# A change to a kernel

A Trainium2 kernel in raw Bass. Each change is traced through the code before it is run; then its result is given, and at the end why.

## The inputs

From the reference program:

~~~python
D_MODEL = 1024
BATCH = 1
SEQ = 1024
DEPTH = 1
D_MIX = D_MODEL
RET_WIDTH = D_MIX // 2
RET_HEADS = 4
RET_HEAD_DIM = RET_WIDTH // RET_HEADS
RET_CHUNK = 128
ROPE_BASE = 10000.0
SSM_WIDTH = D_MIX - RET_WIDTH
SSM_GROUP = 16
SSM_GROUPS = SSM_WIDTH // SSM_GROUP
SSM_STATE = 64
DT_MIN = 1e-3
DT_MAX = 1e-1
D_FF = 4 * D_MODEL
NORM_EPS = 1e-6
IN_COLS = 4 * RET_WIDTH + SSM_WIDTH
_first_inputs = first_inputs
CTX_LEN = 256
GRID_W = 64
D_SSM = D_MODEL
SSM_HEADDIM = 64
SSM_HEADS = D_SSM // SSM_HEADDIM
SSM_GROUPS_2 = 2
D_STATE = 128
D_CONV = 5
CHUNK = 128
D_POOL = D_MODEL
POOL_WINDOWS = (2, 4, 8, 16)
POOL_GROUP = D_POOL // len(POOL_WINDOWS)
D_MIX_2 = D_SSM + D_POOL
D_XBC = D_SSM + 2 * SSM_GROUPS_2 * D_STATE
D_IN_PROJ = D_SSM + D_XBC + 2 * SSM_HEADS + D_POOL
D_FF_2 = 4 * D_MODEL
EPS = 1e-6
IN_SPLITS = (D_SSM, D_SSM + D_XBC, D_SSM + D_XBC + 2 * SSM_HEADS)
_first_inputs_2 = second_inputs
_narrow_inputs = second_inputs
_drawn_inputs = setup_inputs
def setup_inputs(seed=0):
    out = dict(first_inputs(seed))
    for name, value in second_inputs(seed + 1).items():
        if name != "x":
            out[name + "_2"] = value
    return out
def setup_inputs(seed=0):
    import zlib
    import numpy as np
    out = dict(_drawn_inputs(seed))
    spreads = {}
    factors = {}
    for name, (base, spread) in spreads.items():
        noise = np.random.default_rng([zlib.crc32(name.encode()), seed]).standard_normal(out[name].shape)
        drawn = base * np.exp(spread * noise) if base else spread * noise
        out[name] = __import__('jax').numpy.asarray(drawn.astype(out[name].dtype))
    for name, factor in factors.items():
        out[name] = (out[name] * factor).astype(out[name].dtype)
    return out
~~~

## The kernel

This version passes the check below. Parts that the changes do not touch are left out, as marked.

~~~python
import math
from contextlib import ExitStack
import numpy as np
import concourse.bass as bass
from concourse import mybir
from concourse.alu_op_type import AluOpType as ALU
F32 = mybir.dt.float32
F32R = mybir.dt.float32r
I32 = mybir.dt.int32
ACT = mybir.ActivationFunctionType
P = 128
D_MODEL = 1024
SEQ = 1024
KT = D_MODEL // P
NC = SEQ // P
HALF = 512
LINE = 64
LOW_BYTES = 82304
EPS = 1e-6
HEADS = 4
HEAD_DIM = 128
GROUPS = 32
STATE = 64
GROUP_CH = 16
STEP = P // GROUP_CH
NBLK = SEQ // STEP
FT = 4
GPT = GROUPS // FT
GT = GPT // 2
D_FF = 4096
HID = 4
MLP_STEPS = D_FF // P // HID
NEXT_ORDER = [(half, kt) for half in range(2) for kt in range(HID)]
FIRST_ORDER = [(half, kt) for half in range(2) for kt in range(HID - 1)] + [(half, HID - 1) for half in range(2)]
CTX = 256
CC = CTX // P
TOK2 = CTX + SEQ
SSM_HEADS = 16
HDIM = 64
NGRP = 2
HPG = SSM_HEADS // NGRP
XBC_TILES = 12
TAPS = 5
GRID_W = 64
ROWS = SEQ // GRID_W
# ... lines 46 to 54 stand in the diff
PI2_B = float((np.float32(TWO_PI - 6.28125).view(np.uint32) & np.uint32(0xFFFFF000)).view(np.float32))
PI2_C = TWO_PI - PI2_A - PI2_B
PI_LOW = 3.1415925
VEC = {}
_at = 0
for _name, _n in (("mix_pre", KT), ("mix_post", KT), ("mlp_pre", KT), ("mlp_post", KT), ("gn", HEADS),
                  ("mix_pre2", KT), ("mix_post2", KT), ("mlp_pre2", KT), ("mlp_post2", KT),
                  ("ssm_norm", KT), ("pool_scale", KT), ("conv_w", XBC_TILES * TAPS),
                  ("conv_b", XBC_TILES), ("b_ada", 48), ("c", 2 * KT)):
    VEC[_name] = (_at, _at + _n)
    _at += _n
VEC_COLS = _at
PRM = {}
_at = 0
for _name, _n in (("lre", GT), ("lim", GT), ("ldt", GT), ("bre", GT * GROUP_CH), ("bim", GT * GROUP_CH),
                  ("cre", GT * GROUP_CH), ("cim", GT * GROUP_CH)):
    PRM[_name] = (_at, _at + _n)
    _at += _n
PRM_COLS = _at
HC_DECAY, HC_XI, HC_ZETA, HC_GAMMA = 0, P, 2 * P, 2 * P + 1
HC_COLS = 2 * P + 2
IDENT, CENTER, TRI_LE, TRI_GE, TRI_GT, TRI_LT = range(6)
P1_TILES = HEADS * 5
GLU_TILES = 4
P2_TILES = GLU_TILES + 2 * KT
STEP_TILES = 2 * HID
MLP_TILES = (MLP_STEPS + 2) * STEP_TILES
ADA_TILES = 48
XBC_END = P1_TILES + P2_TILES + MLP_TILES + XBC_TILES
UZ_END = XBC_END + 2 * KT
OUT2_END = UZ_END + 2 + 3 * KT
ALL_TILES = OUT2_END + MLP_TILES
class Chain:
    def __init__(self, eng, sem):
        self.eng, self.sem, self.base, self.n = eng, sem, 0, 0
    def link(self, ins):
        self.n += 1
        ins.then_inc(self.sem, 1)
# ... lines 93 to 110 left out
    at = [k.low_at]
# ... lines 112 to 116 left out
        sb.at, at[0] = at[0], at[0] + size
        return nc.alloc_sbuf_tensor_at(name + names, shape, dt, offset=sb.at)
    return sb
def open_kit(nc, ctx, d):
# ... lines 121 to 126 left out
    k.ps = ctx.enter_context(nc.psum_tensor("ps", [P, 8, HALF], F32))
# ... lines 128 to 146 left out
    k.pair_free = [sem("pair_free0"), sem("pair_free1")]
# ... lines 148 to 150 left out
def stream_load(sp, k, first, last):
    with sp.Fori(0, (last - first) // 2) as j:
        for s in range(2):
            n = first + 2 * j + s
            if first:
                sp.wait_ge(k.w_split, n - 1)
            else:
                sp.wait_ge(k.w_split, 2 * j)
            sp.dma_start(k.w_raw[:, s, :], k.wstream[bass.ds(n, 1), :, :].rearrange("a p c -> p (a c)"))\
              .then_inc(k.w_loaded[s], 16)
def stream_split(pool, k, first, last):
    for n in range(first, last):
        s = n % 2
        pool.wait_ge(k.w_loaded[s], (n // 2 + 1) * 16)
        if n >= 2:
            pool.wait_ge(k.tile_done, n - 1)
        pool.tensor_copy(k.w_hi[:, s, :], k.w_raw[:, s, :]).then_inc(k.w_high, 1)
        pool.wait_ge(k.w_high, n + 1)
        pool.tensor_tensor(k.w_lo[:, s, :], k.w_raw[:, s, :], k.w_hi[:, s, :].bitcast(F32),
                           ALU.subtract).then_inc(k.w_split, 1)
# ... lines 171 to 190 left out
def phase1(nc, k, d):
    with ExitStack() as ctx:
# ... lines 193 to 198 left out
        raw, swap, vT, yc = (nc.alloc_sbuf_tensor_at(n, [P, SEQ], F32, offset=sb.at + j * SEQ * 4)
                             for j, n in enumerate(("raw", "swap", "vT", "yc")))
# ... lines 201 to 241 left out
        JOB_AT = {job: n for n, job in enumerate(JOBS)}
        X = [k.ps[:, 4:6, :], k.ps[:, 6:8, :]]
        Xf = [x.rearrange("p a b -> p (a b)") for x in X]
# ... lines 245 to 252 left out
        def _(sp):
# ... lines 254 to 267 left out
            stream_load(sp, k, 2, P1_TILES + 2)
# ... lines 269 to 272 left out
            stream_load(sp, k, P1_TILES + 2, P1_TILES + 4)
# ... lines 274 to 278 left out
        def _(pool):
            pool.memset(k.zeros[:, :], 0.0).then_inc(k.zeroed, 1)
            pool.wait_ge(k.zeroed, 1)
            stream_split(pool, k, 0, 1)
            pool.wait_ge(h_split, KT - 2)
            stream_split(pool, k, 1, P1_TILES + 2)
        @block.tensor
        def _(pe):
            pe.wait_ge(k.w_split, 1)
            pe.wait_ge(ones_set, 2)
            for kt in range(KT):
# ... lines 290 to 295 left out
                for h in range(2):
                    g = (kt + 2 * h) % GROUPS_PE
                    ins = pe.matmul(X[0][32 * g:32 * (g + 1), h, :], k.mean_col[:, :].broadcast_to([P, 32]),
# ... lines 299 to 315 left out
            def transposes(i, j, sources):
                for c, src in enumerate(sources):
# ... lines 318 to 340 left out
            def centred(p):
                job(p, CENTRED)
                read(p, RET_Y)
                for h in range(2):
                    ins = pe.matmul(X[region(p, CENTRED)][:, h, :], k.mats[:, CENTER, :], raw[:, h * HALF:(h + 1) * HALF],
# ... lines 346 to 366 left out
            def kernel_rows(i):
                job(i, K_ROWS)
                pe.wait_ge(gg_ready, i + 1)
                x = X[region(i, K_ROWS)]
# ... lines 371 to 386 left out
            def step(i):
# ... lines 388 to 418 left out
                x = X[region(i, STATES)]
# ... lines 420 to 445 left out
                y_out = [X[region(i, SSM_Y)][:, g % 2, (g // 2) * P:(g // 2 + 1) * P] for g in range(GPT)]
# ... lines 447 to 468 left out
        def _(act):
# ... lines 470 to 529 left out
            def state_transposed(i):
                for j in (HT_RE, HT_IM):
                    job(i, j)
                    evacuate(i, j, hT[:, j - HT_RE, :, :].rearrange("p g s -> p (g s)"), src=X[region(i, j)][:, 0, :])
# ... lines 534 to 536 left out
            def step(i):
# ... lines 538 to 582 left out
                for h in range(2):
                    act.activation(u_blk[:, :].rearrange("p (t g c) -> p g t c", g=GPT, c=GROUP_CH)[:, h:GPT:2, :, :],
                                   X[x][:, h, :].rearrange("p (g t c) -> p g t c", t=STEP, c=GROUP_CH),
# ... lines 586 to 609 left out
        def _(dve):
# ... lines 611 to 745 left out
            def kernel_rows(i):
                job(i, K_ROWS)
                x = region(i, K_ROWS)
                dve.tensor_copy(k_rows[:, :, :].rearrange("p (g j) n -> p j g n", j=2),
                                X[x][0:GROUP_CH, :, :].rearrange("p j (g n) -> p j g n", n=P))\
# ... lines 751 to 768 left out
            def states(i):
# ... lines 770 to 772 left out
                xi = [X[x][:, r, :].rearrange("p (g n) -> p g n", n=NBLK) for r in range(2)]
# ... lines 774 to 1138 left out
def phase2(nc, ctx, k, d, w, turn):
# ... lines 1140 to 1143 left out
    X, Xf = aux(k)
# ... lines 1145 to 1150 left out
    def sync(sp):
        for h in range(2):
            sp.dma_start(w.x[:, :, half_of(h)], d.xT[:, :, half_of(h)]).then_inc(turn.x_loaded, 16)
        stream_load(sp, k, base + 4, base + P2_TILES + 4)
    def gpsimd(pool):
        stream_split(pool, k, base + 2, base + P2_TILES + 2)
    def tensor(pe):
        def centred():
            for h in range(2):
                ins = pe.matmul(X[1][:, h, :], k.mats[:, CENTER, :], raw[:, half_of(h)], start=True, stop=True)
# ... lines 1161 to 1173 left out
        for i in range(GLU_TILES):
# ... lines 1175 to 1177 left out
            tile_products(pe, k, q, g_hi, g_lo, [(X[0][:, h, :], half_of(h)) for h in range(2)], kts=HEADS)\
# ... lines 1179 to 1269 left out
def mlp_phase(nc, ctx, k, d, w, base, name, before, turn, ada=False, out=None, ahead=False):
# ... lines 1271 to 1279 left out
    X, Xf = aux(k)
    pair = [k.ps[:, 2 * q:2 * q + 2, :].rearrange("p a b -> p (a b)") for q in range(2)]
    steps, per = MLP_STEPS - 2, STEP_TILES
    last = base + MLP_TILES
# ... lines 1284 to 1304 left out
    def sync(sp):
        stream_load(sp, k, base + 4, min(last + 4, ALL_TILES))
# ... lines 1307 to 1311 left out
    def gpsimd(pool):
        stream_split(pool, k, base + 2, min(last + 2, ALL_TILES))
    def tensor(pe):
# ... lines 1315 to 1324 left out
        def modulation_rows(i):
            pe.wait_ge(s["ada_part"], i * ROUND_PARTS)
            pe.wait_ge(xs[0], i * (A + OUTS) + (X_BODY - A))
            for t in range(HID):
                ins = pe.matmul(X[0][32 * t:32 * (t + 1), 0, 0:3 * P], k.mean_col[:, :].broadcast_to([P, 32]),
                                ada_sum[:, t, :, :].rearrange("p m c -> p (m c)"), start=True, stop=True)
            ins.then_inc(rows_done, 1)
        def modulation_columns(i):
            pe.wait_ge(xs[0], i * (A + OUTS) + X_BODY)
            pe.wait_ge(xs[1], i * (A + OUTS) + (X_BODY - A))
            for m in range(3):
                ins = pe.transpose(X[1][:, 0, m * P:(m + 1) * P], ada_rows[:, m, :], k.mats[:, IDENT, :])
# ... lines 1337 to 1340 left out
        def half_step(first, h, other):
# ... lines 1342 to 1362 left out
            for t in range(HID):
# ... lines 1364 to 1368 left out
                second_layer(t, q, ([(k.ps[:, 2 * q + h, :], cols)], [(X[q][:, h, :], cols)]), g0,
# ... lines 1370 to 1376 left out
        def step(i, sums):
# ... lines 1378 to 1382 left out
            for t in range(HID):
# ... lines 1384 to 1387 left out
                second_layer(t, q, (both_halves(k, q),
                                    [(X[q][:, h, :], half_of(h)) for h in range(2)]), i * HID + 2 * HID)\
# ... lines 1390 to 1410 left out
    def scalar(act):
        def load(m, index):
            act.dma_start(ada_w[m % 2][:, :], d.ada_w[bass.ds(index, 1), :, :].rearrange("a p c -> p (a c)"))\
               .then_inc(ada_in[m % 2], 16)
        def rows_summed(i):
            act.wait_ge(rows_done, i)
            act.activation(ada_rows[:, :, :].rearrange("p m c -> p (m c)"), X[0][:, 0, 0:3 * P], ACT.Copy,
                           scale=float(D_MODEL)).then_inc(xs[0], 1)
        def columns_summed(i):
            act.wait_ge(ada_done, i)
            sums = X[1][:, 0, 0:3 * P].rearrange("p (m t c) -> p t m c", m=3, t=HID)
# ... lines 1422 to 1525 left out
    def vector(dve):
        ch = Chain(dve, s["chain"])
        tt = dve.tensor_tensor
        def half_step(first, h, other, own):
# ... lines 1530 to 1540 left out
            def take(t):
                q = t % 2
                dve.wait_ge(k.tile_done, n0 + HID + t + 1)
                if first:
                    dve.tensor_copy(w.mix[:, 2 * t, cols], k.ps[:, 2 * q + h, :]).then_inc(k.pair_free[q], 1)
                    dve.tensor_copy(w.mix[:, 2 * t + 1, cols], X[q][:, h, :]).then_inc(xs[q], 1)
                else:
                    tt(w.mix[:, 2 * t, cols], w.mix[:, 2 * t, cols], k.ps[:, 2 * q + h, :], ALU.add)\
                        .then_inc(k.pair_free[q], 1)
                    tt(w.mix[:, 2 * t + 1, cols], w.mix[:, 2 * t + 1, cols], X[q][:, h, :], ALU.add)\
# ... lines 1551 to 1670 left out
def phase4(nc, k, d, v):
    with ExitStack() as ctx:
# ... lines 1673 to 1705 left out
        def _(sp):
# ... lines 1707 to 1710 left out
            stream_load(sp, k, B0 + 4, XBC_END + 4)
        @block.gpsimd
        def _(pool):
            stream_split(pool, k, B0 + 2, XBC_END + 2)
        @block.tensor
        def _(pe):
# ... lines 1717 to 1745 left out
            def transposes(j, q, src, first):
                for m, cs in enumerate((range(0, 4), range(4, 8), range(8, 10))):
# ... lines 1748 to 1796 left out
            gemm(pe, k, XBC_END, 0, XBC_END // 2, v.a_hi, v.a_lo)
            pe.wait_ge(k.pair_free[1], XBC_END // 2)
# ... lines 1799 to 1812 left out
        def _(act):
# ... lines 1814 to 1839 left out
            def token_rows(j, q, cols):
                for m, (c0, c1) in enumerate(((0, 4), (4, 8), (8, 10))):
# ... lines 1842 to 1896 left out
        def _(dve):
# ... lines 1898 to 1952 left out
            def convolve(i, q, tap, bias, evacuated, cols=CONV_COLS):
                out = cv[:, q, 0:cols]
                dve.wait_ge(s["raw_ready"], i + 1)
                dve.wait_ge(k.pair_free[q], evacuated)
# ... lines 1957 to 2019 left out
            ts(v.x_rows[:, :], regions[1][:, 0:SEQ], kind[0], kind[1], ALU.mult, ALU.add).then_inc(s["chain"], 1)
            ts(v.l_rows[:, :], regions[1][:, 0:SEQ], kind[2], kind[0], ALU.mult, ALU.add).then_inc(s["chain"], 1)
            ch.n += 2
            dve.wait_ge(s["chain"], ch.base + ch.n)
def phase5(nc, k, d, v):
    with ExitStack() as ctx:
        def sb(n, shape, dt=F32):
            return ctx.enter_context(nc.sbuf_tensor(n, shape, dt))
        state, y_even, xw = (sb(n, [P, SEQ]) for n in ("state5", "y5", "xw5"))
        big = sb("big5", [P, 4, SEQ])
        pad = sb("pad5", [P, ROWS * (GRID_W + 2 * EDGE)])
        spare = v.tok[:, NC:ALL_C, :].rearrange("p a b -> p (a b)")
        state_f = v.bc[:, :, SEQ:TOK2]
        u_pad = big[:, 0:2, :].rearrange("p a (r c) -> p (a r) c", c=GRID_W)
        u_mid = u_pad[:, EDGE:EDGE + ROWS, :]
        back_tmp = big[:, 2, :]
        area = big[:, 3, :].rearrange("p (r c) -> p r c", r=ROWS)
        sums_r = spare[:, 0:(ROWS + 2 * EDGE) * GRID_W].rearrange("p (r c) -> p r c", c=GRID_W)
        sums_c = spare[:, 0:ROWS * (GRID_W + 2 * EDGE)].rearrange("p (r c) -> p r c", r=ROWS)
        c_pad = pad[:, :].rearrange("p (r c) -> p r c", r=ROWS)
        pooled = c_pad[:, :, EDGE:EDGE + GRID_W]
        cb = pad[:, SEQ:SEQ + NGRP * P].rearrange("p (g t) -> p g t", g=NGRP)
        y_odd = pad[:, 0:SEQ]
        moving = sb("moving5", [P, SSM_HEADS, P], F32R)
        y_of = [y_even[:, :], y_odd]
        ctx_values = [xw, y_even, big[:, 2, :], xw]
        stage = k.ada_w
        s = signals(nc, ctx, "p5", "chain xw_ready moving_ready d_done chosen e_ready w_ready cb_done cb_ready off_done fore_ready "
                                   "st_done state_ready diag_done y_ready y_back y_out0 y_out1 u_in0 u_in1 u_in2 u_in3 z_out d_out "
                                   "dhi dlo x_done x_free0 x_free1 cleared area_in pooled")
        x_free = [s["x_free0"], s["x_free1"]]
        y_out, u_in = [s["y_out0"], s["y_out1"]], [s[f"u_in{t}"] for t in range(SPLIT_EARLY)]
        QUADS = SSM_HEADS // QUAD
        direction = [k.ps[:, r, :].rearrange("p (h t) -> p h t", t=P) for r in range(2)]
        X, Xf = aux(k)
        pair = [k.ps[:, 2 * q:2 * q + 2, :].rearrange("p a b -> p (a b)") for q in range(2)]
        VAL = NGRP * P
        BWD_JOBS = 2
        after = v.consts[:, SC_FORE:SC_FORE + P].bitcast(I32)
# ... lines 2059 to 2067 stand in the diff
        def heads(ap):
            return ap.rearrange("p (h n) -> p h n", h=SSM_HEADS)
        def values(c):
            return heads(v.tok[:, c, VAL:VAL + D_MODEL])
        def per_head(buf, c, r, n=HDIM):
# ... lines 2073 to 2097 stand in the diff
                pool.wait_ge(y_out[q], 16 * NC // 2)
        @block.tensor
        def _(pe):
            def add_state(out, c, weighed=xw):
                for g in range(NGRP):
                    ins = pe.matmul(out[:, g, :], v.tok[:, c, g * P:(g + 1) * P], weighed[:, g * HALF:(g + 1) * HALF],
                                    start=True, stop=True)
                ins.then_inc(s["x_done"], 1)
            def ctx_states(first, cs):
                for m, c in enumerate(cs):
                    pe.wait_ge(s["xw_ready"], first + m + 1)
                    pe.wait_ge(x_free[m], first // 2)
                    add_state(X[m], c, ctx_values[first + m])
            def off(q, c):
                for g in range(NGRP):
                    ins = pe.matmul(X[q][:, g, :], v.bc[:, NGRP + g, c * P:(c + 1) * P], state[:, g * HALF:(g + 1) * HALF],
                                    start=True, stop=True)
                ins.then_inc(s["x_done"], 1)
            ctx_states(0, (NC, NC + 1))
            ctx_states(CC, (ALL_C - 1, ALL_C - 2))
            for i in range(NC):
                c = NC - 1 - i
# ... lines 2120 to 2128 stand in the diff
            def exponents(i, j):
                pe.wait_ge(s["moving_ready"], QUADS * i + j + 1)
                if i or j:
                    pe.wait_ge(s["e_ready"], QUADS * i + j)
                if i and j == 0:
                    pe.wait_ge(s["cb_ready"], i)
                for r in range(2):
                    rows = slice(r * P // 2, (r + 1) * P // 2)
                    ins = pe.matmul(direction[r], v.l_rows[rows, here(i)], moving[rows, j * QUAD:(j + 1) * QUAD, :],
                                    start=True, stop=True)
                ins.then_inc(s["d_done"], 1)
            def z_steps(count):
                for _ in range(count):
                    n, kt = Z0 + z_steps.at // KT, z_steps.at % KT
# ... lines 2143 to 2149 stand in the diff
                                        opens=kt == 0, closes=kt == KT - 1)
                    if kt == KT - 1:
                        ins.then_inc(k.tile_done, 1)
                    z_steps.at += 1
            z_steps.at = 0
            def products_cb(i):
                pe.wait_ge(s["chosen"], QUADS * (i + 1))
                for g in range(NGRP):
                    ins = pe.matmul(k.ps[:, 1, g * P:(g + 1) * P], v.bc[:, g, here(i)], v.bc[:, NGRP + g, here(i)],
                                    start=True, stop=True)
                ins.then_inc(s["cb_done"], 1)
            def own_chunk(i, g):
                pe.wait_ge(s["w_ready"], NGRP * i + g + 1)
                for h in range(g * HPG, (g + 1) * HPG):
                    cols = slice(h % HPG * P, (h % HPG + 1) * P)
                    ins = pe.matmul(Xf[(i + 1) % 2][:, h * HDIM:(h + 1) * HDIM], big[:, i % 2 * NGRP + g, cols],
                                    v.tok[:, i, VAL + h * HDIM:VAL + (h + 1) * HDIM], start=False, stop=True,
                                    skip_group_check=True)
                return ins
            def forward(i):
                y_at, st_at = (i + 1) % 2, i % 2
                pe.wait_ge(s["state_ready"], i + 1)
                for g in range(NGRP):
                    ins = pe.matmul(X[y_at][:, g, :], v.bc[:, NGRP + g, here(i)], state[:, half_of(g)], start=True, stop=True)
# ... lines 2174 to 2182 stand in the diff
                        ins = pe.matmul(X[st_at][:, g, :], v.tok[:, i, g * P:(g + 1) * P], xw[:, half_of(g)],
                                        start=True, stop=True)
                    ins.then_inc(s["st_done"], 1)
                    exponents(i + 1, 1)
                z_steps(FILL[i] > 1)
                pe.wait_ge(s["fore_ready"], i + 1)
                own_chunk(i, 0)
                if i + 1 < NC:
                    exponents(i + 1, 2)
                z_steps(FILL[i] > 3)
# ... lines 2193 to 2206 stand in the diff
            pe.wait_ge(s["dlo"], 2)
            for q in range(2):
                pe.wait_ge(k.pair_free[q], UZ_END // 2)
            for e in range(2):
                tile_products(pe, k, UZ_END % 2, v.a_hi, v.a_lo, [(k.ps[:, 2 * e + h, :], half_of(h)) for h in range(2)],
                              kts=2, at=e * 2 * P)
        @block.scalar
        def _(act):
            def load_area(g):
                act.dma_start(big[:, 3, :], d.pool_area[g, :, :]).then_inc(s["area_in"], 16)
            def rows_out(i, t):
                act.wait_ge(s["pooled"], i + 1)
                act.dma_start(d.u_scr[t, :, :].rearrange("p (r c) -> p r c", r=ROWS), pooled).then_inc(s["d_out"], 16)
            def make_moving(i, j):
                if i:
                    act.wait_ge(s["d_done"], QUADS * (i - 1) + j + 1)
                for h in range(j * QUAD, (j + 1) * QUAD):
                    ins = act.activation(moving[:, h, :], v.x_rows[:, i * P:(i + 1) * P], ACT.Copy,
                                         scale=v.consts[:, SC_HEAD + h:SC_HEAD + h + 1])
                ins.then_inc(s["moving_ready"], 1)
            def z_out(i, q):
                n = z_tile(i)
                act.wait_ge(k.tile_done, n + 1)
                act.wait_ge(s["z_out"], 16 * i)
                act.activation(stage[:, :], pair[q], ACT.Silu).then_inc(k.pair_free[n % 2], 1)
                act.wait_ge(k.pair_free[n % 2], n // 2 + 1)
                act.dma_start(d.z_scr[i, :, :], stage[:, :]).then_inc(s["z_out"], 16)
            load_area(KT // 2 - 1)
            act.wait_ge(s["cleared"], 2)
            for i in range(NC):
                c, t = NC - 1 - i, KT - 1 - i
                act.wait_ge(s["y_ready"], i + 1)
                act.dma_start(d.y_tok[c, :, :], y_even[:, :]).then_inc(s["y_back"], 16)
                n = u_tile(i)
                act.wait_ge(k.tile_done, n + 1)
# ... lines 2242 to 2249 stand in the diff
                if i == 0:
                    for j in range(QUADS):
                        make_moving(0, j)
            def exp(i, j):
                if j:
                    pass
                elif i >= 2:
                    act.wait_ge(s["diag_done"], i - 1)
                else:
                    act.wait_ge(s["pooled"], KT)
                act.wait_ge(s["chosen"], QUADS * i + j + 1)
                act.activation(big[:, i % 2 * NGRP + j // 2, half_of(j % 2)], k.ps[:, 0, :], ACT.Exp).then_inc(s["e_ready"], 1)
            def copy_cb(i):
                act.wait_ge(s["cb_done"], i + 1)
                if i:
                    act.wait_ge(s["w_ready"], 2 * i)
                else:
                    act.wait_ge(s["d_out"], 16 * KT)
                act.activation(pad[:, SEQ:SEQ + NGRP * P], k.ps[:, 1, 0:NGRP * P], ACT.Copy).then_inc(s["cb_ready"], 1)
            def copy_out(i):
                act.wait_ge(s["diag_done"], i + 1)
                if i >= 2:
                    act.wait_ge(y_out[i % 2], 16 * (i // 2))
                elif i:
                    act.wait_ge(s["d_out"], 16 * KT)
                else:
                    act.wait_ge(s["y_back"], 16 * NC)
# ... lines 2277 to 2285 stand in the diff
                    if j + 1 < QUADS and i + 2 < NC:
# ... lines 2287 to 2302 stand in the diff
        def _(dve):
            ch = Chain(dve, s["chain"])
            tt = dve.tensor_tensor
            def weigh(c, r, out=xw[:, :]):
                tt(heads(out), values(c), per_head(v.w_st, c, r), ALU.mult).then_inc(s["xw_ready"], 1)
            def sum_state(c, r, q):
                ch.link(tt(heads(state[:, :]), heads(state[:, :]), per_head(v.e_tot, c, r), ALU.mult))
                tt(state[:, :], state[:, :], Xf[q], ALU.add).then_inc(x_free[q], 1)
            def from_ctx(r, cs, jobs):
                for m, c in enumerate(cs):
                    dve.wait_ge(s["x_done"], jobs + m + 1)
                    if m == 0:
                        dve.tensor_copy(state[:, :], Xf[0]).then_inc(x_free[0], 1)
                        dve.wait_ge(x_free[0], (jobs + 2) // 2)
                    else:
                        sum_state(c, r, m)
                        dve.wait_ge(x_free[m], (jobs + 2) // 2)
            def pool_tile(i):
                t = KT - 1 - i
                width = WINDOWS[t // 2]
                at = EDGE - width // 2
                dve.wait_ge(k.pair_free[u_tile(i) % 2], u_tile(i) // 2 + 1)
                dve.wait_ge(s["d_out"], 16 * i)
                def doubling(src, sums, part, n, last):
                    span = 1
                    while span < width:
                        size = n + width - 2 * span
                        dst = sums if 2 * span < width else last
                        start = at if dst is not last or last is sums else EDGE
                        ch.link(tt(part(dst, start, size), part(src, at, size), part(src, at + span, size), ALU.add))
                        src, span = sums, 2 * span
                doubling(u_pad, sums_r, lambda b, a, n: b[:, a:a + n, :] if b is not c_pad else pooled, ROWS, c_pad)
                doubling(c_pad, sums_c, lambda b, a, n: b[:, :, a:a + n], GRID_W, sums_c)
                dve.wait_ge(s["area_in"], 16 * (i // 2 + 1))
                ch.link(tt(pooled, sums_c[:, :, at:at + GRID_W], area, ALU.mult))
                tt(pooled, pooled, u_mid, ALU.subtract).then_inc(s["pooled"], 1)
            fore, rear = (NC, NC + 1), (ALL_C - 1, ALL_C - 2)
            for m, (c, r) in enumerate([(c, 0) for c in fore] + [(c, 1) for c in rear]):
                if m == 3:
                    dve.wait_ge(s["x_done"], 1)
                weigh(c, r, ctx_values[m][:, :] if m != 2 else ctx_values[m])
            from_ctx(0, fore, 0)
            ch.link(dve.tensor_copy(state_f, state[:, :].rearrange("p (a n) -> p a n", a=4)))
            from_ctx(1, rear, CC)
            weigh(NC - 1, 1)
            for i in range(NC):
                c = NC - 1 - i
                dve.wait_ge(s["y_back"], 16 * i)
                ch.link(tt(heads(y_even[:, :]), values(c), bc(v.own[:, c, :], 2, HDIM), ALU.mult))
                dve.wait_ge(s["x_done"], back + BWD_JOBS * i + 1)
# ... lines 2353 to 2367 stand in the diff
            def weigh_decays(i, g):
                dve.wait_ge(s["cb_ready"], i + 1)
                dve.wait_ge(s["e_ready"], QUADS * i + 2 * (g + 1))
                decays = big[:, i % 2 * NGRP + g, :].rearrange("p (h t) -> p h t", h=HPG)
                tt(decays, decays, bc(cb[:, g, :], 1, HPG), ALU.mult).then_inc(s["w_ready"], 1)
            for j in range(QUADS):
                choose(0, j)
            for i in range(NC):
                weigh_decays(i, 0)
                dve.wait_ge(s["off_done"], i + 1)
                y = heads(Xf[(i + 1) % 2])
                tt(y, y, per_head(v.e_acs, i, 0), ALU.mult).then_inc(s["fore_ready"], 1)
                if i + 1 < NC:
                    choose(i + 1, 0)
                weigh_decays(i, 1)
                if i + 1 < NC:
                    dve.wait_ge(s["state_ready"], i + 1)
                    ch.link(tt(heads(state[:, :]), heads(state[:, :]), per_head(v.e_tot, i, 0), ALU.mult))
# ... lines 2386 to 2392 stand in the diff
                dve.wait_ge(s["dhi"], t + 1)
                tt(v.a_lo[:, t, :], raw_u[t], v.a_hi[:, t, :].bitcast(F32), ALU.subtract).then_inc(s["dlo"], 1)
def phase6(nc, ctx, k, d, w, turn):
    s = signals(nc, ctx, "p6", "d_in0 d_in1 d_in2 d_in3 dhi dlo y_in z_in pool_out pmhi plo x_done x_free0 x_free1 sq added sums "
                               "root inv row raw hi lo")
    part = Engines()
    X, Xf = aux(k)
    pair = [k.ps[:, 2 * q:2 * q + 2, :].rearrange("p a b -> p (a b)") for q in range(2)]
    x_free = [s["x_free0"], s["x_free1"]]
    ident = k.mats[:, IDENT, :]
    PG = KT // NGRP
    FIRST = KT // 2
    POOL0, PM0, Y0 = UZ_END, UZ_END + 2, UZ_END + 2 + KT
    LATE = range(SPLIT_EARLY, KT)
    late_buf = [w.tmp[:, 0, :], w.tmp[:, 1, :], w.acc[:, :], w.gf[:, 0, :]]
    d_in = [s[f"d_in{j}"] for j in range(KT - SPLIT_EARLY)]
    outs = [k.ps[:, 0:2, :], k.ps[:, 2:4, :], X[0], X[1]]
    DONE = 2
    flat = [o.rearrange("p a b -> p (a b)") for o in outs]
    accs = [w.acc[:, :], w.mix[:, PG - 1, :]]
    yz = w.gf[:, :, :]
    vec = lambda name, t: k.vecs[:, VEC[name][0] + t:VEC[name][0] + t + 1]
    def pool_products_done(eng, t):
        p, e = t // FIRST, t % FIRST
        if e < FIRST - 1:
            if t >= DONE:
                eng.wait_ge(s["pool_out"], p * (FIRST - 1) + e + 1 - DONE)
        else:
            eng.wait_ge(k.tile_done, POOL0 + p + 1)
    def sync(sp):
        for j, t in enumerate(LATE):
            sp.dma_start(late_buf[j], d.u_scr[t, :, :]).then_inc(d_in[j], 16)
        sp.dma_start(w.x[:, :, :], d.y_tok.rearrange("c p n -> p c n")).then_inc(s["y_in"], 16)
        sp.dma_start(w.mix[:, :, :], d.z_scr.rearrange("t p n -> p t n")).then_inc(s["z_in"], 16)
        stream_load(sp, k, UZ_END + 4, OUT2_END + 4)
    def gpsimd(pool):
        stream_split(pool, k, UZ_END + 2, OUT2_END + 2)
    def tensor(pe):
        for t in range(DONE, KT):
# ... lines 2432 to 2436 left out
            if t >= SPLIT_EARLY:
                pe.wait_ge(s["dlo"], t // 2 * 2 + 2 - SPLIT_EARLY)
# ... lines 2439 to 2441 left out
        def value_transposes():
            pe.wait_ge(s["y_in"], 16)
            for t in range(KT):
                if t >= 2:
                    pe.wait_ge(x_free[t % 2], t // 2)
# ... lines 2447 to 2450 left out
                ins.then_inc(s["x_done"], 1)
        def square_sums(g):
            pe.wait_ge(s["added"], PG * (g + 1))
            pe.wait_ge(x_free[g], KT // 2)
# ... lines 2455 to 2484 left out
    def scalar(act):
# ... lines 2486 to 2490 left out
        for j, t in enumerate(LATE):
# ... lines 2492 to 2496 left out
        for t in range(KT):
            act.wait_ge(x_free[t % 2], t // 2 + 1)
# ... lines 2499 to 2531 left out
    def vector(dve):
# ... lines 2533 to 2542 left out
        for j, t in enumerate(LATE):
# ... lines 2544 to 2556 left out
        for t in range(KT):
            dve.wait_ge(s["x_done"], t + 1)
            tt(yz[:, t, :], w.mix[:, t, :], Xf[t % 2], ALU.mult).then_inc(x_free[t % 2], 1)
# ... lines 2560 to 2616 left out
            turn2 = Turn(nc, half, "n2", k, w, lambda t: k.vecs[:, VEC["mlp_post"][0] + t:VEC["mlp_post"][0] + t + 1],
                         (lambda t: k.mod[:, MOD_AX, t:t + 1], lambda t: k.mod[:, MOD_BX, t:t + 1]))
            one_block(nc, phase2(nc, half, k, d, w, turn1),
                      mlp_phase(nc, half, k, d, w, P1_TILES + P2_TILES, "m1", turn1, turn2, ada=True,
                                out=d.x2_scr, ahead=True))
        with ExitStack() as half:
            clear_semaphores(nc)
            v = open_scan(nc, half, k)
            phase4(nc, k, d, v)
            phase5(nc, k, d, v)
        with ExitStack() as half:
            clear_semaphores(nc)
            w = open_work(nc, half, "b2", k)
            turn3 = Turn(nc, half, "n3", k, w, lambda t: k.mod[:, MOD_G1, t:t + 1],
                         (lambda t: k.mod[:, MOD_A2, t:t + 1], lambda t: k.mod[:, MOD_B2, t:t + 1]), loads=True)
            turn4 = Turn(nc, half, "n4", k, w, lambda t: k.mod[:, MOD_G2, t:t + 1])
            one_block(nc, phase6(nc, half, k, d, w, turn3),
                      mlp_phase(nc, half, k, d, w, OUT2_END, "m2", turn3, turn4, out=out))
def tile_of(w, m, rows=slice(None)):
    w = w[rows, m * P:(m + 1) * P]
    return w.reshape(-1, P, P).transpose(1, 0, 2).reshape(P, -1)
def weight_stream(a):
    w_in, glu, w_out = a["w_in"][0], a["w_glu"][0], a["w_out"][0]
    w_in2, w_out2, pool_w = a["w_in_2"][0], a["w_out_2"][0], a["pool_w_2"][0]
    out = []
    q0, k0, v0, g0, u0 = (4 * j for j in range(5))
    for i in range(HEADS):
        out += [tile_of(w_in, c + i) for c in (u0, k0, v0, q0, g0)]
    out += [np.concatenate([tile_of(glu, 4 + i), tile_of(glu, i)], axis=1) for i in range(GLU_TILES)]
    out += [tile_of(w_out, m) for m in range(KT)] * 2
    def mlp(w1, w2):
        for b in (0, *range(MLP_STEPS), MLP_STEPS - 1):
            for m in range(HID):
                yield tile_of(w1, b * HID + m)
            rows = slice(b * HID * P, (b + 1) * HID * P)
            for m in range(KT // 2):
                yield np.concatenate([tile_of(w2, 2 * m, rows), tile_of(w2, 2 * m + 1, rows)], axis=1)
    out += mlp(a["w_ff1"][0], a["w_ff2"][0])
# ... lines 2655 to 2661 stand in the diff
    out += [tile_of(w_out2, m, slice(1024, 2048)) for m in range(KT)]
    out += [tile_of(w_out2, m, slice(0, 1024)) for m in range(KT)] * 2
    out += mlp(a["w_mlp1_2"][0], a["w_mlp2_2"][0])
    assert len(out) == ALL_TILES
    return np.ascontiguousarray(np.stack(out))
def columns(v):
    return np.asarray(v).reshape(-1, P).T
def shape_constants():
    f = np.float32
    c = {}
    half = HEAD_DIM // 2
    inv = (f(10000.0) ** (-np.arange(half, dtype=f) / f(half))).astype(f)
    angle = (np.arange(SEQ, dtype=f)[:, None] * inv[None, :]).astype(f).astype(np.float64).T
    cos, sin = np.cos(angle), np.sin(angle)
    c["rope"] = np.stack([np.concatenate([cos, cos]), np.concatenate([-sin, sin])]).astype(f)
    lg = np.log(1.0 - np.exp(np.linspace(math.log(1.0 / 32), math.log(1.0 / 512), HEADS).astype(f).astype(np.float64)))
    lg = lg.astype(f).astype(np.float64)
    idx = np.arange(P, dtype=np.float64)
    scale = HEAD_DIM ** -0.5
    hcs = np.zeros((HEADS + 1, P, HC_COLS), f)
    for h in range(HEADS):
        diff = idx[None, :] - idx[:, None]
        hcs[h, :, HC_DECAY:HC_DECAY + P] = np.where(diff >= 0, np.exp(np.maximum(diff, 0) * lg[h]), 0.0) * scale
        hcs[h, :, HC_XI:HC_XI + P] = np.exp((idx + 1) * lg[h])[None, :]
        hcs[h, :, HC_ZETA] = np.exp((P - 1 - idx) * lg[h]) * scale
        hcs[h, :, HC_GAMMA] = np.exp(P * lg[h])
    c["head_consts"] = hcs
    mats = np.zeros((6, P, P), f)
    mats[IDENT] = np.eye(P)
    mats[CENTER] = np.eye(P) - 1.0 / P
    mats[TRI_LE] = idx[:, None] <= idx[None, :]
    mats[TRI_GE] = idx[:, None] >= idx[None, :]
    mats[TRI_GT] = idx[:, None] > idx[None, :]
    mats[TRI_LT] = idx[:, None] < idx[None, :]
    c["mats"] = mats
    sc = np.zeros((P, SCAN_COLS), f)
    sc[:, SC_FORE:SC_FORE + P] = np.where(idx[None, :] < idx[:, None], MASKED, 0.0)
    sc[:, SC_REAR:SC_REAR + P] = np.where(idx[None, :] > idx[:, None], MASKED, 0.0)
# ... lines 2700 to 2712 left out
def lay_out(a):
# ... lines 2714 to 2720 left out
    o["ada_w"] = np.stack([tile_of(a["w_ada_2"][0], m) for m in order + order[:2]])
# ... lines 2722 to 2758 left out
~~~

## The check

Each version is built for the chip and then run in the instruction-level simulator with its race detector on. The run must end, and the outputs must be finite and agree with the reference within bounds. A version can fail by a data race, a semaphore race, a deadlock, NaN or inf, wrong values, a read of memory that it has not written, or a refusal by the build. The simulator fills memory that was never written with NaN and refuses most reads of bytes that still belong to an earlier tile.

## Change 1, to the kernel above

~~~diff
--- before.py
+++ after.py
@@ -46,9 +46,11 @@
 WINDOWS = (2, 4, 8, 16)
 EDGE = max(WINDOWS) // 2
 SPLIT_EARLY = 4
-BACK_Z = 5
+Z_CHUNKS = (0, 1, 2, 3, 6)
+BACK_Z = len(Z_CHUNKS)
 QUAD = 4
-FILL = (4, 4, 4, 4, 3, 3, 2, 0)
+FILL_0 = (5, 1, 1, 1)
+FILL = (3, 3, 2, 3, 2, 2, 1, 0)
 TWO_PI = 2.0 * math.pi
 ROUND = 12582912.0
 PI2_A = 6.28125
@@ -2059,9 +2061,9 @@
         back = 2 * CC
         fwd = back + BWD_JOBS * NC
         def u_tile(i):
-            return XBC_END + (2 * i if i < BACK_Z else BACK_Z + i)
-        def z_tile(i):
-            return XBC_END + (2 * i + 1 if i < BACK_Z else KT + i)
+            return XBC_END + i + sum(c < i for c in Z_CHUNKS)
+        def z_tile(j):
+            return u_tile(Z_CHUNKS[j]) + 1 if j < BACK_Z else XBC_END + KT + j
         Z0 = z_tile(BACK_Z)
         raw_u = [xw[:, :], big[:, 0, :], big[:, 1, :], stage[:, :]]
         block = ctx.enter_context(nc.Block())
@@ -2073,25 +2075,27 @@
             return bc(buf[:, c, SSM_HEADS * r:SSM_HEADS * (r + 1)], 2, n)
         @block.sync
         def _(sp):
-            stream_load(sp, k, XBC_END + 4, UZ_END + 4)
-            sp.wait_ge(s["z_out"], 16 * KT)
+            stream_load(sp, k, XBC_END + 4, UZ_END + 2)
             sp.wait_ge(s["d_out"], 16 * KT)
             sp.wait_ge(s["st_done"], NC - 1)
-            sp.wait_ge(s["diag_done"], NC - 1)
-            sp.wait_ge(s["z_out"], 16 * KT)
             for t in range(SPLIT_EARLY):
+                if t == 1:
+                    sp.wait_ge(s["diag_done"], NC - 1)
+                if t == SPLIT_EARLY - 1:
+                    stream_load(sp, k, UZ_END + 2, UZ_END + 4)
+                    sp.wait_ge(s["z_out"], 16 * KT)
                 sp.dma_start(raw_u[t], d.u_scr[t, :, :]).then_inc(u_in[t], 16)
         @block.gpsimd
         def _(pool):
             pool.memset(big[:, 0:2, :], 0.0).then_inc(s["cleared"], 1)
             pool.memset(pad[:, :], 0.0).then_inc(s["cleared"], 1)
-            stream_split(pool, k, XBC_END + 2, UZ_END - 1)
+            stream_split(pool, k, XBC_END + 2, UZ_END)
             pool.wait_ge(s["y_back"], 16 * NC)
-            at = UZ_END - 1
+            at = UZ_END
             for i in range(NC):
                 pool.wait_ge(s["y_ready"], NC + i + 1)
                 pool.dma_start(d.y_tok[i, :, :], y_of[i % 2], accum_op=ALU.add).then_inc(y_out[i % 2], 16)
-                if at < UZ_END + 2 and sum(FILL[:i + 2]) >= KT * (at - 1 - Z0):
+                if at < UZ_END + 2 and KT + sum(FILL[:i + 2]) >= KT * (at - 1 - Z0):
                     stream_split(pool, k, at, at + 1)
                     at += 1
             for q in range(2):
@@ -2120,9 +2124,10 @@
                 pe.wait_ge(x_free[0], back // 2 + i)
                 pe.wait_ge(x_free[1], back // 2 + i)
                 off(0, c)
-                pe.wait_ge(s["xw_ready"], back + i + 1)
-                add_state(X[1], c)
-                for n in ([u_tile(i)] if i else []) + ([z_tile(i)] if i < BACK_Z else []):
+                if c:
+                    pe.wait_ge(s["xw_ready"], back + i + 1)
+                    add_state(X[1], c)
+                for n in ([u_tile(i)] if i else []) + ([u_tile(i) + 1] if i in Z_CHUNKS else []):
                     gemm(pe, k, n, n % 2, n // 2, v.a_hi, v.a_lo)
             def here(i):
                 return slice(i * P, (i + 1) * P)
@@ -2143,7 +2148,7 @@
                     if kt == 0:
                         pe.wait_ge(k.w_split, n + 1)
                         if n == Z0:
-                            pe.wait_ge(k.pair_free[1], u_tile(KT - 2) // 2 + 1)
+                            pe.wait_ge(k.pair_free[1], (n - 2) // 2 + 1)
                         else:
                             pe.wait_ge(k.pair_free[(n - 1) % 2], (n - 1) // 2 + 1)
                     ins = tile_products(pe, k, n % 2, v.a_hi, v.a_lo, both_halves(k, 1), kts=1, at=kt * P, kt0=kt,
@@ -2174,9 +2179,9 @@
                 ins.then_inc(s["off_done"], 1)
                 if i + 1 < NC:
                     exponents(i + 1, 0)
-                z_steps(FILL[i] > 0)
+                z_steps(FILL[i] > 2)
                 if i + 1 < NC:
-                    pe.wait_ge(s["xw_ready"], back + NC + i + 1)
+                    pe.wait_ge(s["xw_ready"], back + NC + i)
                     if i:
                         pe.wait_ge(s["y_ready"], NC + i)
                     for g in range(NGRP):
@@ -2193,14 +2198,15 @@
                 own_chunk(i, 1).then_inc(s["diag_done"], 1)
                 if i + 1 < NC:
                     exponents(i + 1, 3)
-                    z_steps(FILL[i] > 2)
+                    z_steps(FILL[i] > 0)
                     products_cb(i + 1)
             pe.wait_ge(k.pair_free[0], u_tile(KT - 1) // 2 + 1)
             for j in range(QUADS):
                 exponents(0, j)
+                z_steps(FILL_0[j])
             products_cb(0)
-            for q in range(2):
-                pe.wait_ge(x_free[q], fwd // 2)
+            pe.wait_ge(x_free[0], fwd // 2)
+            pe.wait_ge(x_free[1], fwd // 2 - 1)
             for i in range(NC):
                 forward(i)
             pe.wait_ge(k.w_split, UZ_END + 1)
@@ -2242,8 +2248,8 @@
                 act.wait_ge(s["pooled"], i)
                 act.activation(u_mid, pair[n % 2].rearrange("p (r c) -> p r c", r=ROWS), ACT.Copy)\
                    .then_inc(k.pair_free[n % 2], 1)
-                if i < BACK_Z:
-                    z_out(i, 1)
+                if i in Z_CHUNKS:
+                    z_out(Z_CHUNKS.index(i), 1)
                 rows_out(i, t)
                 if t % 2 == 0 and t:
                     load_area(t // 2 - 1)
@@ -2277,9 +2283,12 @@
                 act.activation(y_of[i % 2], Xf[(i + 1) % 2], ACT.Copy).then_inc(s["y_ready"], 1)
             for j in range(QUADS):
                 exp(0, j)
-                make_moving(1, j)
+                if j + 1 < QUADS:
+                    make_moving(1, j)
             copy_cb(0)
-            evacuated = BACK_Z
+            z_out(BACK_Z, 1)
+            make_moving(1, QUADS - 1)
+            evacuated = BACK_Z + 1
             for i in range(NC - 1):
                 for j in range(QUADS):
                     exp(i + 1, j)
@@ -2287,16 +2296,17 @@
                         make_moving(i + 2, j)
                 copy_cb(i + 1)
                 copy_out(i)
-                if sum(FILL[:i + 1]) >= KT * (evacuated + 1 - BACK_Z):
+                if KT + sum(FILL[:i + 1]) >= KT * (evacuated + 1 - BACK_Z):
                     z_out(evacuated, 1)
                     evacuated += 1
                 if i + 2 < NC:
                     make_moving(i + 2, QUADS - 1)
             act.wait_ge(k.tile_done, UZ_END)
             for t in range(SPLIT_EARLY):
+                if t == 2:
+                    copy_out(NC - 1)
                 act.wait_ge(u_in[t], 16)
                 act.activation(v.a_hi[:, t, :], raw_u[t], ACT.Copy).then_inc(s["dhi"], 1)
-            copy_out(NC - 1)
             act.wait_ge(s["d_out"], 16 * KT)
             act.wait_ge(s["z_out"], 16 * KT)
         @block.vector
@@ -2353,15 +2363,16 @@
                 tt(heads(back_tmp), heads(Xf[0]), per_head(v.e_acs, c, 1), ALU.mult).then_inc(x_free[0], 1)
                 dve.wait_ge(x_free[0], back // 2 + i + 1)
                 tt(y_even[:, :], y_even[:, :], back_tmp, ALU.add).then_inc(s["y_ready"], 1)
-                dve.wait_ge(s["x_done"], back + BWD_JOBS * i + 2)
-                sum_state(c, 1, 1)
                 if c:
-                    weigh(c - 1, 1)
+                    dve.wait_ge(s["x_done"], back + BWD_JOBS * i + 2)
+                    sum_state(c, 1, 1)
+                    if c > 1:
+                        weigh(c - 1, 1)
+                    else:
+                        weigh(0, 0)
+                else:
+                    dve.tensor_copy(state[:, :].rearrange("p (a n) -> p a n", a=4), state_f).then_inc(s["state_ready"], 1)
                 pool_tile(i)
-            dve.wait_ge(s["pooled"], KT)
-            dve.wait_ge(x_free[1], fwd // 2)
-            dve.tensor_copy(state[:, :].rearrange("p (a n) -> p a n", a=4), state_f).then_inc(s["state_ready"], 1)
-            weigh(0, 0)
             def choose(i, j):
                 dve.wait_ge(s["d_done"], QUADS * i + j + 1)
                 dve.copy_predicated(direction[0], bc(after, 1, QUAD), direction[1]).then_inc(s["chosen"], 1)
@@ -2386,7 +2397,8 @@
                     dve.wait_ge(s["st_done"], i + 1)
                     tt(state[:, :], state[:, :], Xf[i % 2], ALU.add).then_inc(s["state_ready"], 1)
                     choose(i + 1, 1)
-                    weigh(i + 1, 0)
+                    if i + 2 < NC:
+                        weigh(i + 1, 0)
                     choose(i + 1, 2)
                     choose(i + 1, 3)
             for t in range(SPLIT_EARLY):
@@ -2655,7 +2667,7 @@
     out += [tile_of(w_in2, m) for m in (16, 17, 18, 19, 8, 9, 10, 11, 12, 13, 14, 15)]
     u2 = w_in2[:, 2592:3616]
     for m in range(KT):
-        out += [tile_of(u2, KT - 1 - m)] + [tile_of(w_in2, m)] * (m < BACK_Z)
+        out += [tile_of(u2, KT - 1 - m)] + [tile_of(w_in2, j) for j, c in enumerate(Z_CHUNKS) if c == m]
     out += [tile_of(w_in2, m) for m in range(BACK_Z, KT)]
     pool = [[tile_of(pool_w[g], m) for m in range(2)] for g in range(4)]
     out += [np.concatenate(pool[0] + pool[1], axis=1), np.concatenate(pool[2] + pool[3], axis=1)]
~~~

### Trace

1. Hunks in order.
 - Constants: `Z_CHUNKS=(0,1,2,3,6)`, `BACK_Z` stays 5, new `FILL_0`, new `FILL`.
 - `u_tile`/`z_tile`: tile numbers, hence pairs (banks 0-1, 2-3), `pair_free` and weight slots.
 - sync: last two weight loads move; waits before the DMAs into `xw`, `big` and `stage` are spread out.
 - gpsimd: split runs to `UZ_END`; late-split condition gains KT.
 - PE backward: no `add_state` at c=0, so `x_done` and `x_free[1]` lose one.
 - PE: Z0 wait, `xw_ready` threshold, z-step placement, `FILL_0` steps, `x_free[1]` threshold.
 - ACT: z evacuations, `make_moving(1,3)` and `copy_out(7)` move.
 - DVE: last backward trip restores `state`; `weigh(0,0)` is earlier; `weigh(7,0)` is dropped.
 - Host: weight order.

2. Numbers. P1 and P2 have 20 tiles each and the MLP has 80, plus 12 XBC, so `XBC_END`=132 and `UZ_END`=148. u tiles for i=0..7: 132,134,136,138,140,141,142,144. z tiles: 133,135,137,139,143,145,146,147. Every tile in 132..147 occurs once, and Z0=145. The host emits u(m), then the z whose chunk equals m: z0 to z3 after m=0..3, z4 after m=6, then z5 to z7. The same order.

3. Do the pairs agree? PE uses `gemm(pe, k, n, n % 2, n // 2`. u5=141 goes to pair 1, and ACT reads `pair[n % 2]`. z4=143 is odd, matching `z_out(Z_CHUNKS.index(i), 1)`. The odd count runs 139→70, 141→71, 143→72; the even count has 142→72, 144→73. `pool_tile` waits on `u_tile(i) % 2` with `u_tile(i) // 2 + 1`, which is 71 on pair_free[1] for i=5. These agree.

4. Z0 wait: `(n - 2) // 2 + 1` = 72 on pair_free[1], the evacuation of tile 143. All later z tiles use banks 2-3. Tile 146 waits for pair_free[1]>=73, from `z_out(5)`; tile 147 waits for pair_free[0]>=74, from `z_out(6)`. The final waits want 74 on both; 147 gives pair_free[1] its 74. Exact.

5. Step counts. `FILL_0` sums to 8, which is tile 145. `FILL` cumulates 3,6,8,11,13,15,16,16. The guards >2, >1, >3, >0 issue 3,3,2,3,2,2,1,0 steps, and the >0 guard sits under `i + 1 < NC`, where trip 7 has 0. Tile 146 closes in forward(2), 147 in forward(6).

6. Can ACT's evacuations deadlock with PE? `z_out(5)` follows `copy_cb(0)`, whose cb_done comes after all `FILL_0` steps, so tile_done 146 is reachable. `make_moving(1,3)` needs d_done 4, already issued; exponents(1,3) comes later in forward(0). The z step in forward(0) needs only `z_out(5)`. For `evacuated`=6 the condition is 8+cum>=16, true at i=2, after `copy_cb(3)` and `copy_out(2)`. Both need only forward(2). PE forward(3) reaches exponents(4,0), which wants moving 17, e_ready 16 and cb_ready 4; all precede `z_out(6)` on ACT. Then tile 147 waits for it. No circle. `z_out(7)` needs cum 16, at i=6, after tile 147 closes. Eight evacuations in all.

7. gpsimd. Splitting 147 waits for tile_done 146, which is tile 145, in the opening of the forward pass; no y output is needed there. Tile 148: sum(FILL[:i+2])>=8 at i=1, waiting for tile_done 147 in forward(2). `copy_out(2)` and `copy_out(3)` want y_out[0], y_out[1]>=16, from trips 0 and 1, already issued. Tile 149: 16 at i=5, waiting for forward(6). `copy_out(6)` wants y_out[0]>=48 (trips 0,2,4) and `copy_out(7)` wants y_out[1]>=48 (1,3,5). All are issued before that block.

8. sync. The first load covers 136..149, an even count; 149 waits for w_split 148, supplied before the y loop. The moved load covers 150 and 151 and waits for w_split 149 and 150, supplied by the trip-1 and trip-5 splits. It issues after diag_done 7, and neither split depends on sync's u DMAs. Slot parity is kept because 150 is even.

9. Is DMA into `xw` safe at st_done 7? The last `weigh` is now `weigh(6,0)` at i=5 (`if i + 2 < NC`), read by forward(6), whose matmul gives st_done 7. The removed `weigh(7,0)` would have written later; with it gone nothing writes `xw` afterwards. `big[:,0]` and `big[:,1]` hold chunk 6's decays; t=1 waits for diag_done 7, and chunk 7 uses slots 2 and 3. `stage` waits for z_out 128. The u_scr reads follow d_out 128.

10. `x_done`: 4 context jobs, then 14 over i=0..6, then one: 19. DVE at i=7 waits for 4+14+1=19, reachable. `x_free[0]` reaches 2+8=10=`fwd // 2`; `x_free[1]` reaches 2+7=9=`fwd // 2 - 1`. PE at i=7 waits for 9 on both before `off`, also reachable.

11. `xw_ready`: 4 context, 5 after `weigh(7,1)`, 11 after i=5, 12 from `weigh(0,0)` at i=6. PE at i=6 waits for 11. forward(i) waits for 12+i: 12 at i=0, 18 at i=6; `weigh(6,0)` is the 18th. Does `weigh(0,0)` overwrite `xw` under PE's read for chunk 1? DVE first waits for x_done 4+12+2=18, the completion of that add_state. Closed.

12. `state` is now restored inside the last backward trip, with `dve.wait_ge(x_free[1], fwd // 2)` removed. The DRAIN after each DVE op is no visibility fence per the Trainium skill's VectorE page, so a wait or an explicit drain is needed. PE waited for x_free[1]>=9 (sum_state of i=6) before off(7), and DVE waits for x_done 19 before the trip's multiply. That orders both the old DVE write and PE's read before the copy. `state_f` was written under `ch.link`. forward(0) waits for state_ready 1.

13. The `pooled` wait is also removed from DVE. What follows it there is `choose`, touching banks 0-1, consts and no pad. `weigh_decays` touches big and cb only after e_ready and cb_ready; exp(0,0) waits for `pooled` KT and copy_cb(0) for d_out 128. PE's exponents(0,0) waits for pair_free[0]>=73, so u7 is evacuated from banks 0-1.

14. Banks. Open z groups live in banks 2-3 while exponents and cb use 0-1 and states use 4-7, so no `start` clears an open group. forward(0) writes X[1] after x_free[1] 9 and X[0] after x_free[0] 10.

15. ACT tail. Writing `a_hi[:,0]` follows `tile_done` 148, so no product still reads it. `copy_out(7)` now comes after two u conversions; those need st_done 7 and diag_done 7, not trip 7's output. PE's final products want dlo 2, DVE needs dhi 1 and 2, all ahead of `copy_out(7)`. gpsimd then sends y_odd and waits for y_out. No loop.

16. Weighing: every counter balances and every removed wait has a replacement path. The riskiest new access is the early `tensor_copy` into `state`; `dve.wait_ge(s["x_done"], back + BWD_JOBS * i + 1)`, behind PE's x_free[1] wait, closes it. Bodies of `gemm` and `Chain` are left out in part. The forecast is a pass.

Verdict before the run: it passes the check (chance of passing: 90 in 100).

### Result

The version passed the check. It also gave the right result on a Trainium2 chip.

## Why change 1 passed

A near version failed with a data race:

~~~text
RaceCondition: Single-core race (core 0)
WRITE(xw5) without proper synchronization with prior op WRITE(xw5) that updates p5_u_in0 to 16, but this WRITE only waited on p5_u_in0 >= 0 since its last clear or decrement (64 increments before that are not counted). The prior op is SDMA packets on HWDGE queue of SP (qSPDynamicHW) engines 0,1,2,3,4,5,6,7,8,9,10,11,12,13,14,15 (#191 on engine 0).
Prior Instruction I-10003 :  SP DMACopy wait:S[p5_st_done]>=7 out=[dt.float32@xw5_set:[[1024, 128], [1, 1024]]] in=[dt.float32@u_rows_set:[[1024, 128], [1, 1024]]] queue=qSPDynamicHW mode=Copy oob_is_err=True cce_op=AluOpType.bypass single_packet=False ant_dge_precooked=True  update:S[p5_u_in0]+=16
[cut]
~~~

From that version to this one:

~~~diff
--- before.py
+++ after.py
@@ -2398,5 +2398,6 @@
                     tt(state[:, :], state[:, :], Xf[i % 2], ALU.add).then_inc(s["state_ready"], 1)
                     choose(i + 1, 1)
-                    weigh(i + 1, 0)
+                    if i + 2 < NC:
+                        weigh(i + 1, 0)
                     choose(i + 1, 2)
                     choose(i + 1, 3)
~~~

The weakest place is the DMA `sp.dma_start(raw_u[t], ...)` at t=0, whose target is `xw`. The change moved `sp.wait_ge(s["z_out"], 16 * KT)` from before all four DMAs to t=3, so t=0 now waits for d_out 128 and st_done 7. st_done 7 says only that forward(6)'s state matmuls have read `xw`.

`if i + 2 < NC:` keeps that enough. The last write of `xw` by the Vector engine is `weigh(6, 0)`, at i=5. forward(6) waits for it as xw_ready 18 and reads it before it raises st_done to 7.

The near version also ran `weigh(7, 0)` at i=6, after its own `dve.wait_ge(s["st_done"], i + 1)` for 7. The engine and the DMA were released by the same count, and nothing ordered them. The message names the DMA waiting on `p5_st_done>=7` and a second write of `xw5` without a wait on `p5_u_in0`. It does not name that writer; `weigh(7, 0)` is the likely one.

The kernel before the change had `weigh(7, 0)` too. There z_out 128 came before t=0. The last z evacuation follows `exp(7, 3)`, which waits for chosen 32, given after that weigh on the Vector engine.

The trace in hindsight. Step 9 decided it: it asked whether the DMA into `xw` is safe at st_done 7, placed the last weigh at i=5 and tied its reader to st_done 7. It also saw that `weigh(7,0)` "would have written later", which is the near version's race. Step 16 ranked the early `tensor_copy` into `state` as riskiest, while the near run shows `xw` to be the tighter place; that is a ranking, and steps 11 and 12 hold. Recounted: x_done 19, x_free 10 and 9, xw_ready 12 and 18, `FILL` total 16, tiles 132 to 147. The body of `gemm` is left out, and the printed tile order rests on it; the pass settles that doubt for the simulator, and the chip run gave the right result.

To carry over. When a wait before a DMA into a reused buffer is moved later or narrowed, list every writer of that buffer, and check that the remaining waits cover the last one, including a write whose result nobody reads.
